# A change to a kernel

A Trainium2 kernel in raw Bass. Each change is traced through the code before it is run; then its result is given, and at the end why.

## The inputs

From the reference program:

~~~python
D_MODEL = 1024
BATCH = 1
SEQ = 1024
DEPTH = 2
DEC_BATCH = 8
DEC_SEQ = 8
PAST_LEN = 8192
PAGE_SIZE = 128
GLA_HEADS = 4
GLA_DK = 32
GLA_DV = 64
GLA_WIDTH = GLA_HEADS * GLA_DV
GLA_LOWRANK = 16
GLA_GATE_TAU = 16.0
GLA_CHUNK = 32
LRU_WIDTH = 256
LRU_BLOCKS = 4
LRU_BLOCK_W = LRU_WIDTH // LRU_BLOCKS
CONV_WIDTH = 4
LRU_C = 8.0
MLA_HEADS = 8
MLA_NOPE = 64
MLA_ROPE = 32
MLA_V = 64
MLA_WIDTH = MLA_HEADS * MLA_V
MLA_Q_LORA = 256
MLA_KV_LORA = 128
ROPE_THETA = 10000.0
ATTN_Q_BLOCK = 128
MIX_WIDTH = GLA_WIDTH + LRU_WIDTH + MLA_WIDTH
D_FF = -(-8 * D_MODEL // (3 * 256)) * 256
DEEPNORM_ALPHA = (2.0 * DEPTH) ** 0.25
DEEPNORM_BETA = (8.0 * DEPTH) ** -0.25
IN_SIZES = (GLA_HEADS * GLA_DK, GLA_HEADS * GLA_DK, GLA_WIDTH, GLA_WIDTH, GLA_LOWRANK,
            LRU_WIDTH, LRU_WIDTH, MLA_Q_LORA, MLA_KV_LORA, MLA_ROPE)
IN_COLS = sum(IN_SIZES)
kernel_name = 'hybrid_gla_rglru_mla_deepnorm_adaln_step'
~~~

The reference program's inputs, by name, type and shape:

~~~text
x_prompt: float32 [1, 1024, 1024]
x_sample: float32 [8, 8, 1024]
c_prompt: float32 [1, 1024]
c_sample: float32 [8, 1024]
state_gla: float32 [2, 8, 4, 32, 64]
state_lru: float32 [2, 8, 256]
state_conv: float32 [2, 8, 3, 256]
cache_ckv: float32 [2, 640, 128, 128]
cache_krope: float32 [2, 640, 128, 32]
page_table: int32 [8, 64]
ln_in_g: float32 [1024]
ln_in_b: float32 [1024]
w_ada: float32 [2, 1024, 6144]
b_ada: float32 [2, 6144]
w_in: float32 [2, 1024, 1712]
gla_w_gate: float32 [2, 16, 128]
gla_b_gate: float32 [2, 128]
gla_norm_g: float32 [2, 64]
lru_conv_w: float32 [2, 4, 256]
lru_conv_b: float32 [2, 256]
lru_w_a: float32 [2, 4, 64, 64]
lru_b_a: float32 [2, 256]
lru_w_x: float32 [2, 4, 64, 64]
lru_b_x: float32 [2, 256]
lru_lambda: float32 [2, 256]
mla_q_norm_g: float32 [2, 256]
mla_w_uq: float32 [2, 256, 8, 96]
mla_kv_norm_g: float32 [2, 128]
mla_w_uk: float32 [2, 128, 8, 64]
mla_w_uv: float32 [2, 128, 8, 64]
w_out: float32 [2, 1024, 1024]
ln1_g: float32 [2, 1024]
ln1_b: float32 [2, 1024]
ffn_w_gu: float32 [2, 1024, 5632]
ffn_w_down: float32 [2, 2816, 1024]
ln2_g: float32 [2, 1024]
ln2_b: float32 [2, 1024]
~~~

## The kernel

This version passes the check below. Parts that the changes do not touch are left out, as marked.

~~~python
from contextlib import ExitStack
import numpy as np
import concourse.bass as bass
from concourse import mybir
F32 = mybir.dt.float32
BF16 = mybir.dt.bfloat16
F32R = mybir.dt.float32r
I32 = mybir.dt.int32
ALU = mybir.AluOpType
ACT = mybir.ActivationFunctionType
AX = mybir.AxisListType
P = 128
# ... lines 13 to 19 left out
T = TP + TS
NBLK = 9
# ... lines 22 to 24 left out
H_GLA, DK, DV = 4, 32, 64
# ... lines 26 to 49 left out
C_CM, C_ONE, C_SM, C_RT, C_RC, C_CS, C_RM, C_SEL, C_II, C_N = 1164, 1292, 1420, 1932, 2220, 3308, 3820, 3828, 3837, 3901
def up(n):
    return -(-n // 32) * 32
def rows(blk):
    return P if blk < SMP else TS
def constants(n_phys):
# ... lines 56 to 60 left out
        same = t[:, None] // ch == t[None, :] // ch
# ... lines 62 to 68 left out
    for h in range(H_GLA):
        c[DK * h:DK * h + DK, C_BD + DV * h:C_BD + DV * h + DV] = 1.0
# ... lines 71 to 92 left out
def build(nc, a, out, n_phys):
    ctx = ExitStack()
    with ctx:
        base0 = -(-nc.sbuf_base // 64) * 64
        def at(name, off, shape, dt=F32):
            return nc.alloc_sbuf_tensor_at(name, shape, dt, offset=base0 + off)[:]
# ... lines 99 to 101 left out
        CST = at("consts", o_c, [P, C_N])
# ... lines 103 to 123 left out
        GQT = at("gqT", o, [P, T]); o += up(T * 4)
# ... lines 125 to 136 left out
        PSUM = ctx.enter_context(nc.psum_tensor("psum", [P, 8, 512], F32))
        def bank(i, n=1):
            return PSUM[:, i:i + n, :].rearrange("p b x -> p (b x)")
        ident = CST[:, C_ID:C_ID + P]
        ones = CST[:, C_ONE:C_ONE + P]
# ... lines 142 to 171 left out
        def bc(ap, n):
            return ap.unsqueeze(len(ap.shape)).to_broadcast(list(ap.shape) + [n])
# ... lines 174 to 222 left out
        def group_norm(name, zr, g_col, b_col, sh, sc, added, rows_at, back_psum):
# ... lines 224 to 245 left out
            def back(pe, g, c):
# ... lines 247 to 254 left out
                for blk in blks[g]:
                    r, t1 = rows(order[blk]), order[blk] * P - t0
                    ins = pe.transpose(back_psum(g, c)[:, t1:t1 + r],
                                       zr(blk)[0:r, c // 4, c % 4 * P:c % 4 * P + P], CST[0:r, C_ID:C_ID + r])
# ... lines 259 to 363 left out
        def of(name, at=None):
# ... lines 365 to 387 left out
        def ada_turn(pe, p):
            for m in (2 * p, 2 * p + 1):
                ins = pe.matmul(bank(7)[:, m * 9:m * 9 + 9], AEV[:, (m % 2) * P:(m % 2) * P + P],
                                CST[:, C_SEL:C_SEL + 9], start=True, stop=True)
# ... lines 392 to 431 left out
        def stage_in():
# ... lines 433 to 445 left out
            with nc.Block() as block:
# ... lines 447 to 497 left out
                def read(eng, par, g):
# ... lines 499 to 511 left out
                    else:
                        t0, w = GROUPS[n]
                        wp = min(t0 + w, TP) - t0
                        if i == 0:
                            ins = put(GQT[:, t0:t0 + w], ps[:, 0:w], DK ** -0.5)
# ... lines 517 to 564 left out
                def _(dve):
# ... lines 566 to 569 left out
                    def kr_rope():
                        v = CST[:, C_RT:C_RT + NBLK * 32].rearrange("p (b x) -> p b x", b=NBLK)
# ... lines 572 to 598 left out
                            ins = dve.scalar_tensor_tensor(dq, dq, RQ[:, 0, blk:blk + 1], GQ, ALU.mult, ALU.mult)
                            if blk == NBLK - 1:
                                ins.then_inc(s_mn, 1)
                    lk = chain(dve, "in_dve")
                    for k in range(KD):
                        dve.wait_ge(s_hh, k + 1)
                        dve.tensor_tensor(HIL[:, k].bitcast(F32R), HT[:, k], HIN[:, k], ALU.subtract).then_inc(s_hl, 1)
                        dve.wait_ge(s_bh, k + 1)
                        dve.tensor_tensor(WBL[:, k].bitcast(F32R), WBR[:, k], wbh(k), ALU.subtract).then_inc(s_bl, 1)
                    for k in range(KD):
                        dve.wait_ge(s_ah, k + 1)
                        dve.tensor_tensor(WAL[:, k].bitcast(F32R), WAR[:, k], WAH[:, k], ALU.subtract).then_inc(s_al, 1)
                    for g in range(len(items)):
                        if g == GT0 - 6:
                            split(0)
                        elif g >= GT0 and (g - GT0) % 3 == 0 and (g - GT0) // 3 + 1 < NT:
                            split((g - GT0) // 3 + 1)
                        if g % 2 == 1:
                            read(dve, 1, g)
                            latent_norm(g)
                @block.gpsimd
                def _(pool):
                    pool.memset(TOKB[TS:P, SMP, :], 0.0).then_inc(s_mz, 1)
                    pool.wait_ge(s_mz, 1)
                    pool.wait_ge(s_mm, GT0)
                    pool.memset(LXP[:, :, 0:3], 0.0)
        LR, XC = HT[:, 0:2], HT[:, 2:4]
        LA = at("lru_a", o_lxp, [P, 2, T])
        o = o_small
        WLRU = at("w_lru", o, [P, 2, 2, P]); o += up(4 * P * 4)
        CVS = at("conv_state", o, [P, 2, SB, 3]); o += up(2 * SB * 3 * 4)
        CVO = at("conv_new", o, [P, 2, 9, 3]); o += up(2 * 27 * 4 + 8)
        H0 = at("lru_h0", o, [P, 2, SB]); o += up(2 * SB * 4)
        HN = at("lru_hn", o, [P, 2, 9]); o += up(72 + 24)
        SPL = at("softplus", o, [P, 2, 2]); o += up(32)
        SP8 = at("softplus8", o, [P, 2]); o += up(32)
        assert o <= r1
        o = r2
        GB = at("log_forget", o, [P, NBLK, P]); o += up(NBLK * P * 4)
        o_gx = o
        GX = at("gla_tmp", o, [P, 5, H_GLA * DV]); o += up(5 * 256 * 4)
        GSQ = at("gla_squares", o_lxp, [P, 6, H_GLA * DV])
# ... lines 641 to 647 stand in the diff
        AM = at("gla_attn", o, [P, 2, H_GLA, P]); o += up(4096)
        SR = at("gla_state_ring", o, [P, 12, DV]); o += up(12 * DV * 4)
        SBD = at("gla_state_blocks", o, [P, 8, 256]); o += up(8 * 1024)
        SSC = at("gla_sample_states", o, [P, SB, DV]); o += up(SB * DV * 4)
        GLT = at("glrT", o, [LOWRANK + 1, T])
        WG = at("gla_w_gate", o + up(T * 4), [LOWRANK + 1, P])
        GN = at("gla_norm_g", o_small + 2880, [P, DV])
        assert o_small + 2880 + 256 <= r1
        LI = [at("lru_i_0", o, [P, T]), at("lru_i_1", o_gx, [P, T])]
        LV = [at("lru_inv_0", o, [P, T]), at("lru_inv_1", o_gx, [P, T])]
        Q2M = at("gla_q_by_seq", o, [P, SB, TS]); o += up(SB * TS * 4)
        K2M = at("gla_k_by_seq", o, [TS, SB, P]); o += up(SB * P * 4)
        GS = at("gla_rms", o, [P, NBLK * H_GLA]); o += up(NBLK * 16)
        assert o <= (end - 1024) // 32 * 32, (o, end)
        def stage_gla():
            s_in, s_si, s_out, s_z, s_g1 = sem("gla_in"), sem("gla_states_in"), sem("gla_stored"), sem("gla_zeroed"), sem("glrT_ones")
            s_li, s_st, s_cv = sem("lru_weights_in"), sem("conv_state_placed"), sem("conv_rows_kept")
            s_xc, s_g, s_r, s_sp, s_l, s_la, s_th, s_lv = (sem(x) for x in (
                "xc_ready", "lru_gate_in_psum", "lru_sigmoid_done", "softplus_done", "decay_log", "decay_exp", "lru_tanh",
                "lru_inverse"))
            s_lf, s_lq, s_ix, s_h, s_ge, s_hn, s_mx, s_ln, s_wg = (sem(x) for x in (
                "lru_factor", "lru_root", "lru_ix", "lru_h", "lru_gelu", "lru_last", "lru_mixed", "lru_log", "gate_weighted"))
            s_gt, s_gc, s_gp, s_a, s_ab = (sem(x) for x in (
                "glrT_in_psum", "glrT_copied", "gate_in_psum", "gate_abs_ln", "log_forget_ready"))
            s_cum, s_cl, s_e, s_f, s_at_, s_am, s_o, s_u, s_uh, s_s, s_bd = (sem(x) for x in (
                "cumulated", "clamped", "gla_exp", "gla_factors", "attn_in_psum", "attn_masked",
                "gla_o_in_psum", "update_in_psum", "update_half_in_psum", "states_ready", "state_blocks_ready"))
            s_oc, s_k2, s_n, s_sq, s_sw, s_og, s_t, s_tc, s_td = (sem(x) for x in (
                "gla_o_copied", "sample_factors", "gla_rms_sum", "gla_rms_root", "gate_silu", "gla_gated", "gla_turned",
                "gla_turn_read_act", "gla_turn_read_dve"))
            s_aw = [sem("w_ada_pair_0_in"), sem("w_ada_pair_1_in")]
# ... lines 679 to 684 stand in the diff
            def chunks(blk):
                return P // GC if blk < SMP else SB
            def gate_rows(g):
                b0, b1 = GCHUNKS[g]
                return (P, (b1 - b0) * P) if g < 2 else (TS, P)
            with nc.Block() as block:
                @block.sync
                def _(sp):
                    sp.dma_start(CVS, of("conv_state")).then_inc(s_li, 16)
                    sp.dma_start(WG[0:LOWRANK], of("gla_w_gate")).then_inc(s_in, 16)
                    sp.dma_start(WG[LOWRANK:LOWRANK + 1], of("gla_b_gate")).then_inc(s_in, 16)
                    sp.dma_start(WLRU, of("w_lru")).then_inc(s_li, 16)
                    sp.dma_start(H0, of("lru_state")).then_inc(s_li, 16)
                    sp.dma_start(GN, of("gla_norm_g").partition_broadcast(P)).then_inc(s_si, 16)
                    sp.dma_start(SSC, of("gla_state")).then_inc(s_si, 16)
                    ada_load(sp, pairs, s_aw, s_aa)
                    sp.wait_ge(s_cv, 1)
                    sp.dma_start(of("conv_out"), CVO).then_inc(s_out, 16)
                    sp.wait_ge(s_hn, 1)
                    sp.dma_start(of("lru_out"), HN).then_inc(s_out, 16)
                    sp.wait_ge(s_s, SMP)
                    sp.dma_start(of("gla_prompt"), SR[:, 4 * SMP % 12]).then_inc(s_out, 16)
                    sp.wait_ge(s_s, NBLK)
                    sp.dma_start(of("gla_sample"), SSC).then_inc(s_out, 16)
                    sp.wait_ge(s_out, 64)
                @block.gpsimd
                def _(pool):
                    pool.memset(GLT, 1.0).then_inc(s_g1, 1)
                    pool.memset(TOKA[TS:P, SMP, :], 0.0).then_inc(s_z, 1)
                    pool.memset(OG[TS:P, SMP, :], 0.0).then_inc(s_z, 1)
# ... lines 715 to 721 stand in the diff
                    lk(pool.tensor_copy(LXS[:, 0, :, 0:3], CVS[:, 0, :, :]))
                    pool.tensor_copy(LXS[:, 1, :, 0:3], CVS[:, 1, :, :]).then_inc(s_st, 1)
                    for c in range(2):
                        lk(pool.tensor_copy(CVO[:, c, 0, :], LXP[:, c, TP:TP + 3]))
                        ins = pool.tensor_copy(CVO[:, c, 1:9, :], LXS[:, c, :, ST:ST + 3])
                        if c == 0:
                            lk(ins)
                    ins.then_inc(s_cv, 1)
                    for c in range(2):
                        pool.wait_ge(s_r, 6 * (c + 1))
                        pool.tensor_tensor(XC[:, c], LI[c], XC[:, c], ALU.mult).then_inc(s_ix, 1)
                    pool.wait_ge(s_sw, 1)
                    pool.wait_ge(s_si, 32)
                    gate = TOKA[:, :, 256:512].rearrange("p b (h v) -> p b h v", h=H_GLA)
                    for h in range(H_GLA):
                        ins = pool.tensor_tensor(gate[:, :, h, :], gate[:, :, h, :],
                                                 GN.unsqueeze(1).to_broadcast([P, NBLK, DV]), ALU.mult)
                    ins.then_inc(s_wg, 1)
                    for c in range(2):
                        pool.wait_ge(s_ge, c + 1)
                        pool.wait_ge(s_h, c + 1)
                        pool.wait_ge(s_hn, 1)
                        pool.tensor_tensor(XC[:, c], LG[:, c], XC[:, c], ALU.mult).then_inc(s_mx, 1)
                @block.tensor
                def _(pe):
                    for g, (b0, b1) in enumerate(GCHUNKS):
                        for b in range(b0, b1):
                            n = rows(b)
                            ins = pe.transpose(bank(g)[0:LOWRANK, (b - b0) * P:(b - b0) * P + n], TOKB[0:n, b, 0:LOWRANK],
                                               CST[0:n, C_ID:C_ID + n])
                        ins.then_inc(s_gt, 1)
                    pe.wait_ge(s_in, 32)
                    for g, (b0, b1) in enumerate(GCHUNKS):
                        pe.wait_ge(s_gc, g + 1)
                        for b in range(b0, b1):
                            n = rows(b)
                            ins = pe.matmul(bank(3 + g)[0:n, (b - b0) * P:(b - b0) * P + P], GLT[:, b * P:b * P + n], WG,
                                            start=True, stop=True)
                        ins.then_inc(s_gp, 1)
                    def cumulate(blk):
                        n, nch = rows(blk), chunks(blk)
                        cg, cl = (C_GP, C_LP) if blk < SMP else (C_GS, C_LS)
                        if blk:
                            pe.wait_ge(s_f, blk)
                        pe.matmul(bank(0)[:, 0:2 * n + nch], GB[0:n, blk, :], CST[0:n, cg:cg + 2 * n + nch],
                                  start=True, stop=True)
                        pe.matmul(bank(1)[0:n, 0:P], CST[0:n, cl:cl + n], GB[0:n, blk, :], start=True, stop=True)
                        pe.transpose(bank(1)[0:n, P:2 * P], GKT[:, blk * P:blk * P + n], ident).then_inc(s_cum, 1)
                    def attend(blk):
                        n = rows(blk)
                        pe.wait_ge(s_f, blk + 1)
                        if blk:
                            pe.wait_ge(s_s, blk)
                            pe.wait_ge(s_am, blk)
                        def update(c):
                            b = slice(GC * c, GC * c + GC)
                            for h in range(H_GLA):
                                k = slice(DK * h, DK * h + DK)
# ... lines 780 to 792 stand in the diff
                        pe.wait_ge(s_k2, 1)
                        for b in range(SB):
                            for h in range(H_GLA):
                                k = slice(DK * h, DK * h + DK)
                                ins = pe.matmul(bank(4)[k, DV * b:DV * b + DV], K2M[:, b, k],
                                                TOKA[0:TS, SMP, DV * h:DV * h + DV], start=True, stop=True)
# ... lines 799 to 805 stand in the diff
                            pe.matmul(bank(3)[0:n, DV * h:DV * h + DV], AM[0:n, blk % 2, h, 0:n],
                                      TOKA[0:n, blk, DV * h:DV * h + DV], start=(h == 0), stop=True,
                                      skip_group_check=True)
                        pe.wait_ge(s_bd, blk + 1)
                        for c in range(nch):
                            if blk < SMP:
                                b = slice(GC * c, GC * c + GC)
                                ins = pe.matmul(bank(3)[b, 0:256], Q2[:, blk % 3, b], SBD[:, blk % 2 * 4 + c, :],
                                                start=False, stop=True, skip_group_check=True)
                            else:
                                ins = pe.matmul(bank(3)[0:n, 0:256], Q2M[:, c, :], SBD[:, c, :], start=False,
                                                stop=True, skip_group_check=True)
                        ins.then_inc(s_o, 1)
                    def turn(g):
                        c, b0, b1 = turns[g]
                        for b in range(b0, b1):
                            n = rows(b)
                            ins = pe.transpose(bank(g % 3)[:, (b - b0) * P:(b - b0) * P + n], OG[0:n, b, c * P:c * P + P],
                                               CST[0:n, C_ID:C_ID + n])
                        ins.then_inc(s_t, 1)
                    def lru_gates(c, w):
                        pe.wait_ge(s_xc, c + 1)
                        for i, (t0, n) in enumerate(GROUPS):
                            k = 6 * c + 3 * w + i
                            if k >= 4:
                                pe.wait_ge(s_r, k - 3)
                            pe.matmul(bank(2 + k % 4)[:, 0:n], WLRU[:, w, c, :], XC[:, c, t0:t0 + n],
                                      start=True, stop=True).then_inc(s_g, 1)
                    def pair(q):
                        ada_pair(pe, pairs, q, s_aw, s_ac, s_aa)
                    pe.wait_ge(s_az, 1)
                    pair(0)
                    pe.wait_ge(s_ab, len(GCHUNKS))
                    cumulate(0)
                    pe.wait_ge(s_li, 48)
                    pair(1)
                    pair(2)
                    for c in range(2):
                        for w in range(2):
                            lru_gates(c, w)
                            pair(3 + 2 * c + w)
                    for s in range(1, NBLK + 2):
                        if s < NBLK:
# ... lines 849 to 857 left out
                            output(s - 2)
                    pe.wait_ge(s_ac, len(pairs))
                    ada_turn(pe, pairs[-1]).then_inc(s_at, 1)
                    for g in range(len(turns)):
                        pe.wait_ge(s_og, 1 if g < 4 else 2)
                        if g >= 3:
                            pe.wait_ge(s_td if (g - 3) % 2 == 0 else s_tc, (g - 3) // 2 + 1)
                        turn(g)
                def turned(eng, copy, par, done):
                    for g in range(par, len(turns), 2):
                        c, b0, b1 = turns[g]
                        w = min(b1 * P, T) - b0 * P
                        eng.wait_ge(s_t, g + 1)
                        copy(HT[:, c, b0 * P:b0 * P + w], bank(g % 3)[:, 0:w]).then_inc(done, 1)
                @block.scalar
                def _(act):
                    lk = chain(act, "gla_act")
                    lk(act.activation(SPL[:, 0, :], PRM[:, Q_LAM:Q_LAM + 2], ACT.Abs))
                    act.wait_ge(s_g1, 1)
                    for g, (b0, b1) in enumerate(GCHUNKS):
                        w = min(b1 * P, T) - b0 * P
                        act.wait_ge(s_gt, g + 1)
                        act.copy(GLT[0:LOWRANK, b0 * P:b0 * P + w], bank(g)[0:LOWRANK, 0:w]).then_inc(s_gc, 1)
                    gx = GX.rearrange("p b x -> p (b x)")
                    def gate_tmp(g):
                        n, w = gate_rows(g)
                        return gx[0:n, GCHUNKS[g][0] * P:GCHUNKS[g][0] * P + w], bank(3 + g)[0:n, 0:w]
                    lk(act.activation(SPL[:, 0, :], SPL[:, 0, :], ACT.Exp, scale=-1.0))
                    for g in range(len(GCHUNKS)):
                        v, ps = gate_tmp(g)
                        act.wait_ge(s_gp, g + 1)
                        ins = act.activation(v, ps, ACT.Abs)
                    lk(ins)
                    for g in range(len(GCHUNKS)):
                        v, _ = gate_tmp(g)
                        ins = act.activation(v, v, ACT.Exp, scale=-1.0)
                    lk(ins)
                    for g in range(len(GCHUNKS)):
                        v, _ = gate_tmp(g)
                        act.activation(v, v, ACT.Ln, bias=1.0).then_inc(s_a, 1)
                    act.activation(SPL[:, 1, :], SPL[:, 0, :], ACT.Ln, bias=1.0).then_inc(s_sp, 1)
                    def blocks_of(blk):
# ... lines 900 to 906 stand in the diff
                            act.wait_ge(s_o, blk - 1)
                        for half in range(1 if blk < SMP else 2):
                            if blk == SMP:
                                act.wait_ge(s_o, SMP - 1 + half)
                            for h in range(H_GLA):
                                k = slice(DK * h, DK * h + DK)
                                if blk < SMP:
                                    ins = act.copy(SBD[k, blk % 2 * 4:blk % 2 * 4 + 4, DV * h:DV * h + DV],
                                                   SR[k, 4 * blk % 12:4 * blk % 12 + 4])
                                else:
                                    ins = act.copy(SBD[k, 4 * half:4 * half + 4, DV * h:DV * h + DV],
                                                   SSC[k, 4 * half:4 * half + 4])
                        ins.then_inc(s_bd, 1)
                    def exps(blk):
                        n, nch = rows(blk), chunks(blk)
                        x = EX[:, blk % 2]
                        if blk >= 2:
                            act.wait_ge(s_f, blk - 1)
                            act.wait_ge(s_s, blk - 1)
                        act.wait_ge(s_cum, blk + 1)
                        act.activation(x[:, 2, 0:n], bank(0)[:, n:2 * n], ACT.Exp)
                        act.activation(EG[:, blk % 2, 0:nch], bank(0)[:, 2 * n:2 * n + nch], ACT.Exp)
                        act.activation(x[0:n, 3, :], bank(1)[0:n, 0:P], ACT.Exp).then_inc(s_e, 1)
                        act.wait_ge(s_cl, blk + 1)
                        act.activation(x[:, 1, 0:n], x[:, 0, 0:n], ACT.Exp, scale=-1.0)
                        act.activation(x[:, 4, 0:n], x[:, 0, 0:n], ACT.Exp).then_inc(s_e, 1)
                    def sigmoids(c, w):
                        dst, b = ((LR[:, c], Q_BA), (LI[c], Q_BX))[w]
                        for i, (t0, n) in enumerate(GROUPS):
                            k = 6 * c + 3 * w + i
                            act.wait_ge(s_g, k + 1)
                            act.activation(dst[:, t0:t0 + n], bank(2 + k % 4)[:, 0:n], ACT.Sigmoid,
                                           bias=PRM[:, b + c:b + c + 1]).then_inc(s_r, 1)
                    def recurrence(s):
                        for c in range(2):
                            if s == 2:
                                act.wait_ge(s_l, c + 1)
                                act.wait_ge(s_cv, 1)
                                act.activation(LA[:, c], LR[:, c], ACT.Exp, scale=-1.0).then_inc(s_la, 1)
                            elif s == 3:
                                act.wait_ge(s_la, c + 1)
                                act.activation(LR[:, c], LR[:, c], ACT.Tanh).then_inc(s_th, 1)
# ... lines 949 to 960 left out
                        if s == 8:
                            act.wait_ge(s_z, 1)
# ... lines 963 to 976 left out
                        if s <= NBLK:
                            for q in range(2 * s + 5, min(2 * s + 7, len(pairs))):
                                if q % 2 == 0:
                                    blocks_of(s - 1)
                                kept(q)
                            if 2 * s + 6 >= len(pairs):
                                blocks_of(s - 1)
                        recurrence(s)
                    for i, (b0, b1) in enumerate(HALVES):
                        v = GS[:, H_GLA * b0:H_GLA * b1]
                        act.wait_ge(s_n, i + 1)
                        act.activation(v, v, ACT.Sqrt, scale=1.0 / DV, bias=EPS[:, 1:2]).then_inc(s_sq, 1)
                    turned(act, act.copy, 1, s_tc)
                @block.vector
                def _(dve):
                    lk = chain(dve, "gla_dve")
                    dve.memset(bank(6)[:, 0:256], 0.0).then_inc(s_az, 1)
                    def conv(c, sample):
                        y, ys = XC[:, c, 0:TP], XC[:, c, TP:T].rearrange("p (b t) -> p b t", b=SB)
                        for kk in range(4):
                            w = PRM[:, Q_CW + 4 * c + kk:Q_CW + 4 * c + kk + 1]
                            x, xs = LXP[:, c, kk:kk + TP], LXS[:, c, :, kk:kk + ST]
                            o_, i_ = (ys, xs) if sample else (y, x)
                            if kk == 0:
                                lk(dve.tensor_scalar(o_, i_, w, PRM[:, Q_CB + c:Q_CB + c + 1], ALU.mult, ALU.add))
                            else:
                                ins = dve.scalar_tensor_tensor(o_, i_, w, o_, ALU.mult, ALU.add)
                                if kk < 3:
                                    lk(ins)
                        ins.then_inc(s_xc, 1) if sample else lk(ins)
                    conv(0, False)
                    dve.wait_ge(s_st, 1)
                    conv(0, True)
                    gx, gb = GX.rearrange("p b x -> p (b x)"), GB.rearrange("p b x -> p (b x)")
                    for g, (b0, b1) in enumerate(GCHUNKS):
                        n, w = gate_rows(g)
                        dve.wait_ge(s_a, g + 1)
                        dve.scalar_tensor_tensor(gb[0:n, b0 * P:b0 * P + w], bank(3 + g)[0:n, 0:w], 0.0,
                                                 gx[0:n, b0 * P:b0 * P + w], ALU.min, ALU.subtract).then_inc(s_ab, 1)
                    dve.wait_ge(s_sp, 1)
                    lk(dve.tensor_scalar(SP8, PRM[:, Q_LAM:Q_LAM + 2], -1.0, 0.0, ALU.mult, ALU.max))
                    lk(dve.tensor_tensor(SP8, SP8, SPL[:, 1, :], ALU.add))
# ... lines 1019 to 1025 stand in the diff
                        dve.wait_ge(s_cum, blk + 1)
                        dve.wait_ge(s_e, 2 * blk + 1)
                        dve.tensor_scalar(x[:, 0, 0:n], bank(0)[:, 0:n], 40.0, -40.0, ALU.min, ALU.max).then_inc(s_cl, 1)
                        if blk >= 2:
                            dve.wait_ge(s_u, blk - 1)
                        if blk >= 3:
                            dve.wait_ge(s_o, blk - 2)
                        dve.tensor_tensor(Q2[:, blk % 3, 0:n], GQT[:, t0:t0 + n], x[:, 2, 0:n], ALU.mult)
                        ins = dve.tensor_tensor(K2[0:n, blk % 2, :], bank(1)[0:n, P:2 * P], x[0:n, 3, :], ALU.mult)
                        if blk == SMP:
                            lk(ins)
                            dve.tensor_tensor(Q2M, Q2[:, blk % 3, 0:n].unsqueeze(1).to_broadcast([P, SB, TS]),
                                              CST[:, C_CS:C_CS + 512].rearrange("p (b t) -> p b t", b=SB), ALU.mult)
                            dve.tensor_tensor(K2M, K2[0:TS, blk % 2, :].unsqueeze(1).to_broadcast([TS, SB, P]),
                                              bc(CST[0:TS, C_RM:C_RM + SB], P), ALU.mult).then_inc(s_k2, 1)
                    def second(blk):
                        n, t0 = rows(blk), blk * P
# ... lines 1043 to 1059 stand in the diff
                        if blk == SMP:
                            dve.wait_ge(s_bd, NBLK)
                            lk(dve.tensor_tensor(SSC, SSC, bc(EG[:, blk % 2, 0:SB], DV), ALU.mult))
                            dve.tensor_tensor(SSC, SSC, bank(4).rearrange("p (b v) -> p b v", b=SB),
                                              ALU.add).then_inc(s_s, 1)
                            return
                        if blk >= 2:
                            dve.wait_ge(s_bd, blk - 1)
                        for c in range(P // GC):
                            k = 4 * blk + c
                            ins = dve.scalar_tensor_tensor(SR[:, (k + 1) % 12, :], SR[:, k % 12, :], EG[:, blk % 2, c:c + 1],
                                                           bank(4 + c % 2)[:, DV * (c // 2):DV * (c // 2) + DV],
                                                           ALU.mult, ALU.add)
                            if c < P // GC - 1:
                                lk(ins)
                        ins.then_inc(s_s, 1)
                        dve.wait_ge(s_s, blk + 1)
                    def keep(blk):
                        n = rows(blk)
                        dve.wait_ge(s_o, blk + 1)
                        dve.tensor_copy(OG[0:n, blk, :], bank(3)[0:n, 0:256]).then_inc(s_oc, 1)
                    def squares(i):
                        b0, b1 = HALVES[i]
                        dve.wait_ge(s_oc, b1)
                        x = (GX if i else GSQ)[:, 0:b1 - b0, :]
                        if i == 0:
                            dve.wait_ge(s_hn, 1)
                        lk(dve.tensor_tensor(x, OG[:, b0:b1], OG[:, b0:b1], ALU.mult))
                        dve.tensor_reduce(GS[:, H_GLA * b0:H_GLA * b1], x.rearrange("p b (h v) -> p (b h) v", h=H_GLA),
                                          AX.X, ALU.add).then_inc(s_n, 1)
                    def gated(i):
                        b0, b1 = HALVES[i]
                        v = GS[:, H_GLA * b0:H_GLA * b1]
                        o4 = OG[:, b0:b1].rearrange("p b (h v) -> p (b h) v", h=H_GLA)
                        dve.wait_ge(s_sq, i + 1)
                        if i == 0:
                            dve.wait_ge(s_wg, 1)
                        lk(dve.reciprocal(v, v))
                        lk(dve.tensor_tensor(o4, o4, bc(v, DV), ALU.mult))
                        dve.tensor_tensor(OG[:, b0:b1], OG[:, b0:b1], TOKA[:, b0:b1, 256:512], ALU.mult).then_inc(s_og, 1)
                    def recurrence(s):
                        for c in range(2):
# ... lines 1102 to 1174 left out
        def stage_mla_prompt():
            s_inw, s_inv, s_inq = sem("w_uk_in"), sem("w_uv_in"), sem("w_uq_in")
            s_out, s_z = sem("mla_rows_stored"), sem("mla_zeroed")
# ... lines 1178 to 1219 left out
            with nc.Block() as block:
# ... lines 1221 to 1233 left out
                def _(pool):
                    lk = chain(pool, "mla_pool")
                    pool.memset(QRB, 0.0).then_inc(s_z, 2)
                    pool.wait_ge(s_z, 2)
# ... lines 1238 to 1241 left out
                    for n, i in enumerate(on_pool):
# ... lines 1243 to 1249 left out
                        if g == 2:
# ... lines 1251 to 1256 left out
                            ins.then_inc(s_z, 1)
                @block.tensor
                def _(pe):
                    for g, (kind, i, c) in enumerate(turns):
# ... lines 1261 to 1267 left out
                        elif kind == "k":
                            for x, b in enumerate(blocks(i)):
                                ins = pe.transpose(bank(g % 8)[0:ROPE, x * P:x * P + rows(b)], KRN[0:rows(b), b, :],
                                                   CST[0:rows(b), C_ID:C_ID + rows(b)])
                        else:
                            lo = B_KV if kind == "c" else B_DQ + c * P
                            for x, b in enumerate(blocks(i)):
                                ins = pe.transpose(bank(g % 8)[:, x * P:x * P + rows(b)], TOKB[0:rows(b), b, lo:lo + P],
                                                   CST[0:rows(b), C_ID:C_ID + rows(b)])
# ... lines 1277 to 1372 left out
                    pe.wait_ge(s_z, 2 + H)
# ... lines 1374 to 1451 left out
                def _(dve):
# ... lines 1453 to 1456 left out
                    def read(i):
# ... lines 1458 to 1473 left out
                        if hp >= 2 and n == 2:
                            dve.wait_ge(s_z, 2 + 2 * (hp - 1) + f)
                        dve.tensor_tensor(QT[64:96, s, t0:t0 + w], ps[64:96, 0:w],
                                          CST[64:96, C_RC + t0:C_RC + t0 + w], ALU.mult)
                        dve.tensor_tensor(RTMP[64:96, 0:w], ps[96:128, 0:w],
                                          CST[96:128, C_RC + t0:C_RC + t0 + w], ALU.mult).then_inc(s_pd, 1)
# ... lines 1480 to 1514 left out
                    dve.tensor_tensor(SNEW.rearrange("p b q -> p (b q)"), bank(7)[0:TS, :],
                                      CST[0:TS, C_SM:C_SM + 512], ALU.add).then_inc(s_nc, 1)
# ... lines 1517 to 1544 left out
        def stage_mla_sample():
# ... lines 1546 to 1553 left out
            s_f, s_fp, s_fw, s_fo, s_fk, s_w, s_wc = (sem(x) for x in (
# ... lines 1555 to 1566 left out
            with nc.Block() as block:
# ... lines 1568 to 1591 left out
                def _(pe):
# ... lines 1593 to 1605 left out
                    def scores(s):
# ... lines 1607 to 1612 left out
                        for i, (q, k) in enumerate(((QRH, R4H), (QRL, R4H), (QRH, R4L))):
                            for y in range(2):
                                r = slice(64 * y, 64 * y + 64)
# ... lines 1616 to 1646 left out
                    for b in range(SB):
                        ins = pe.transpose(bank(7)[0:TS, b * TS:b * TS + TS], SN2[:, b, :], CST[0:TS, C_ID:C_ID + TS])
# ... lines 1649 to 1666 left out
                    pe.wait_ge(s_f, 1)
                    pe.transpose(bank(1)[:, 0:SB], HMX[:, 2, :], CST[0:SB, C_ID:C_ID + SB]).then_inc(s_fp, 1)
                    pe.wait_ge(s_f, 2)
                    pe.matmul(bank(2)[0:64, 0:SB], CST[:, C_II:C_II + 64], FND[:, 1, :], start=True, stop=True)
                    pe.matmul(bank(2)[64:P, 0:SB], CST[:, C_II:C_II + 64], FND[:, 1, :], start=True,
                              stop=True).then_inc(s_fp, 1)
                    pe.wait_ge(s_f, 3)
                    for b in range(SB):
                        ins = pe.matmul(bank(5)[:, b * 64:b * 64 + 64], ACC[:, b, :], CST[:, C_II:C_II + 64],
# ... lines 1676 to 1729 left out
                def _(dve):
# ... lines 1731 to 1783 left out
                    dve.tensor_tensor(HMX[:, 2].rearrange("p (f q) -> p f q", f=2),
                                      HMX[:, 1, 0:64].unsqueeze(1).to_broadcast([SB, 2, 64]),
                                      HMX[:, 0].rearrange("p (f q) -> p f q", f=2), ALU.subtract).then_inc(s_f, 1)
                    dve.wait_ge(s_fw, 1)
                    dve.tensor_tensor(FND[:, 1, :], LTD, FND[:, 0, :], ALU.mult).then_inc(s_f, 1)
# ... lines 1789 to 1791 left out
                    dve.tensor_tensor(ACC, ACC, bc(FND[:, 0, :], L), ALU.mult).then_inc(s_f, 1)
# ... lines 1793 to 1903 left out
        def stage_out_ffn():
# ... lines 1905 to 1916 left out
            s_um, s_uh, s_ul = (sem(x) for x in ("ffn_act_ready", "ffn_act_rounded", "ffn_act_rest"))
# ... lines 1918 to 1935 left out
            with nc.Block() as block:
# ... lines 1937 to 2114 left out
                def _(act):
# ... lines 2116 to 2149 left out
                    def act_rounded(m, h):
# ... lines 2151 to 2153 left out
                        act.copy(UH[:, f, w * h:w * h + w].bitcast(F32R), UR[:, f, w * h:w * h + w]).then_inc(s_uh, 1)
# ... lines 2155 to 2272 left out
                def _(dve):
                    lk, lk2 = chain(dve, "out_dve"), chain(dve, "ffn_dve")
                    if final:
                        dve.tensor_tensor(GBD, ident.unsqueeze(1).to_broadcast([P, 16, P]), bc(PRM[:, Q_LN2G:Q_LN2G + 16], P),
# ... lines 2277 to 2331 left out
                    def tail_rest(h):
                        v = slice(4 * h, 4 * h + 4)
                        dve.wait_ge(s_dh, KD * (NQ - 1) + h + 1)
                        dve.tensor_tensor(WLL[:, v].bitcast(F32R), WLR[:, v], WLH[:, v], ALU.subtract).then_inc(s_dl, 1)
                    def act_rest(m, h):
                        w = HALVES[m // NF][0][1]
                        f, v = m - PAIRS[PART[m]][0], slice(w * h, w * h + w)
                        dve.wait_ge(s_uh, 2 * m + h + 1)
                        dve.tensor_tensor(UL[:, f, v].bitcast(F32R), UR[:, f, v], UH[:, f, v],
                                          ALU.subtract).then_inc(s_ul, 1)
                    def acts_rest(m):
                        f = m - PAIRS[PART[m]][0]
                        v = slice(0, 2 * HALVES[m // NF][0][1])
                        dve.wait_ge(s_uh, 2 * m + 2)
# ... lines 2346 to 2351 left out
                    def step(m, i):
# ... lines 2353 to 2372 left out
                        if i == 3:
                            dve.wait_ge(s_u3, m + 1)
                            dve.tensor_tensor(UTS[:, 2:4, 0:w], p.unsqueeze(1).to_broadcast([P, 2, w]), UTS[:, 1:4:2, 0:w],
# ... lines 2376 to 2551 left out
        def stage_start():
# ... lines 2553 to 2556 left out
            s_eps, s_cv, s_cp, s_ct, s_z = (sem(x) for x in (
# ... lines 2558 to 2573 left out
            with nc.Block() as block:
                @block.sync
                def _(sp):
                    sp.dma_start(CROW, a["c_rows"]).then_inc(s_cr, 16)
                    sp.dma_start(CST[:, 0:P], a["consts"][:, 0:P]).then_inc(s_id, 16)
# ... lines 2579 to 2582 left out
                    sp.dma_start(CST[:, C_SEL:C_N], a["consts"][:, C_SEL:C_N]).then_inc(s_sel, 16)
# ... lines 2584 to 2589 left out
                    sp.dma_start(CST[:, P:C_SEL], a["consts"][:, P:C_SEL]).then_inc(s_rest, 16)
# ... lines 2591 to 2624 left out
                def _(pe):
                    pe.wait_ge(s_id, 16)
                    pe.wait_ge(s_cv, 1)
                    for c in range(KD):
                        ins = pe.transpose(bank(4)[:, c * 9:c * 9 + 9], SROW[:, c * P:c * P + P], CST[0:9, C_ID:C_ID + 9])
                    ins.then_inc(s_cp, 1)
                    pe.wait_ge(s_ct, 1)
                    pe.wait_ge(s_z, 1)
# ... lines 2633 to 2637 left out
                    def back(g):
# ... lines 2639 to 2642 left out
                        for t in range(t0, t0 + w, P):
                            r_ = min(P, t0 + w - t)
                            ins = pe.transpose(back_bank(g)[:, t - t0:t - t0 + r_], Z[0:r_, t // P, c * P:c * P + P],
                                               CST[0:r_, C_ID:C_ID + r_])
# ... lines 2647 to 2654 left out
                    for j in range(NA1):
                        pe.wait_ge(s_row, j + 1)
                        for m in range(4 * j, 4 * j + 4):
                            ins = pe.matmul(bank(4)[:, m * 9:m * 9 + 9], AV1[:, j, (m % 4) * P:(m % 4) * P + P],
                                            CST[:, C_SEL:C_SEL + 9], start=True, stop=True)
                    ins.then_inc(s_done, 1)
                @block.vector
                def _(dve):
# ... lines 2663 to 2665 left out
                    dve.memset(bank(0, NA1), 0.0).then_inc(s_z, 1)
# ... lines 2667 to 2713 left out
                    dve.tensor_copy(BC, CST[:, C_CM:C_CM + P])
# ... lines 2715 to 2722 left out
def kernel(**inputs):
# ... lines 2724 to 2799 left out
    gla_s = np.moveaxis(g["gla_sample"], 2, 1).reshape(DEPTH, SB, H_GLA, DK, DV)
    return (
        g["y_prompt"][None], g["y_sample"].reshape(SB, ST, D),
        g["gla_prompt"].reshape(DEPTH, 1, H_GLA, DK, DV), gla_s,
# ... lines 2804 to 2807 left out
~~~

## The check

Each version is built for the chip and then run in the instruction-level simulator with its race detector on. The run must end, and the outputs must be finite and agree with the reference within bounds. A version can fail by a data race, a semaphore race, a deadlock, NaN or inf, wrong values, a read of memory that it has not written, or a refusal by the build. The simulator fills memory that was never written with NaN and refuses most reads of bytes that still belong to an earlier tile.

## Change 1, to the kernel above

~~~diff
--- before.py
+++ after.py
@@ -641,7 +641,7 @@
         OG = at("gla_o", o, [P, NBLK, H_GLA * DV]); o += up(NBLK * 256 * 4)
         EX = at("gla_exps", o, [P, 2, 5, P]); o += up(10 * P * 4)
         EG = at("gla_chunk_decay", o, [P, 2, 8]); o += up(64)
-        QB = at("gla_q_blocks", o, [P, 2, H_GLA, P]); o += up(1024 * 4)
+        QP = at("gla_q_prime", o, [P, 2, P]); o += up(1024)
         KP = at("gla_k_prime", o, [P, 2, P]); o += up(1024)
         Q2 = at("gla_q_inter", o, [P, 3, P]); o += up(1536)
         K2 = at("gla_k_inter", o, [P, 2, P]); o += up(1024)
@@ -679,6 +679,7 @@
             s_aa, s_ac, s_at, s_av = sem("ada_rows_in_psum"), sem("ada_rows_kept"), sem("ada_turned"), sem("ada_ready")
             s_az = sem("ada_bank_zero")
             pairs = range(M_G1 // 2 if layer[0] == DEPTH - 1 else 0, ADA_PAIRS)
+            ATT = PSUM[:, 2:4, 256:512].rearrange("p b (j t) -> p b j t", j=2)
             HALVES = [(0, 6), (6, NBLK)]
             turns = [(c, b0, b1) for b0, b1 in ((0, 4), (4, 6), (6, NBLK)) for c in range(2)]
             GCHUNKS = [(0, 4), (4, 8), (8, NBLK)]
@@ -715,7 +716,6 @@
                     pool.wait_ge(s_g1, 1)
                     pool.wait_ge(s_z, 2)
                     pool.memset(SR[:, 0, :], 0.0)
-                    pool.memset(QB, 0.0).then_inc(s_z, 1)
                     pool.memset(SBD, 0.0).then_inc(s_z, 1)
                     pool.wait_ge(s_li, 48)
                     lk = chain(pool, "lru_pool")
@@ -780,13 +780,21 @@
                                 ins = pe.matmul(bank(4 + c % 2)[k, DV * (c // 2):DV * (c // 2) + DV], K2[b, blk % 2, k],
                                                 TOKA[b, blk, DV * h:DV * h + DV], start=True, stop=True)
                             return ins
+                        def score(h):
+                            k = slice(DK * h, DK * h + DK)
+                            return pe.matmul(ATT[0:n, h % 2, h // 2, 0:n], KP[k, blk % 2, 0:n], QP[k, blk % 2, 0:n],
+                                             start=True, stop=True)
+                        if blk >= 2:
+                            pe.wait_ge(s_oc, blk - 1)
                         if blk < SMP:
                             update(0)
-                            update(1).then_inc(s_uh, 1)
-                        pe.matmul(bank(2)[0:n, 0:H_GLA * n].rearrange("s (h t) -> s h t", h=H_GLA), KP[:, blk % 2, 0:n],
-                                  QB[:, blk % 2, :, 0:n], start=True, stop=True).then_inc(s_at_, 1)
+                            update(1)
+                        score(0)
+                        score(1).then_inc(s_uh, 1)
+                        pe.wait_ge(s_uh, blk + 1)
+                        score(2)
+                        score(3).then_inc(s_at_, 1)
                         if blk < SMP:
-                            pe.wait_ge(s_uh, blk + 1)
                             update(2)
                             update(3).then_inc(s_u, 1)
                             return
@@ -799,7 +807,7 @@
                         ins.then_inc(s_u, 1)
                     def output(blk):
                         n, nch = rows(blk), chunks(blk)
-                        pe.wait_ge(s_am, blk + 1)
+                        pe.wait_ge(s_am, min(blk + 2, NBLK))
                         if blk:
                             pe.wait_ge(s_oc, blk)
                         for h in range(H_GLA):
@@ -900,7 +908,7 @@
                         if blk < SMP:
                             act.wait_ge(s_s, blk + 1)
                         if blk == 0:
-                            act.wait_ge(s_z, 4)
+                            act.wait_ge(s_z, 3)
                         if blk == SMP:
                             act.wait_ge(s_si, 32)
                         elif blk >= 2:
@@ -1019,7 +1027,7 @@
                     lk(dve.tensor_scalar(SP8, SP8, LRU_C, None, ALU.mult))
                     conv(1, False)
                     conv(1, True)
-                    dve.wait_ge(s_z, 4)
+                    dve.wait_ge(s_z, 3)
                     def first(blk):
                         n, t0 = rows(blk), blk * P
                         x = EX[:, blk % 2]
@@ -1043,17 +1051,13 @@
                         x = EX[:, blk % 2]
                         dve.wait_ge(s_e, 2 * blk + 2)
                         dve.tensor_tensor(KP[:, blk % 2, 0:n], GKT[:, t0:t0 + n], x[:, 1, 0:n], ALU.mult)
-                        for h in range(H_GLA):
-                            b = slice(DK * h, DK * h + DK)
-                            ins = dve.tensor_tensor(QB[b, blk % 2, h, 0:n], GQT[b, t0:t0 + n], x[b, 4, 0:n], ALU.mult)
-                        ins.then_inc(s_f, 1)
+                        dve.tensor_tensor(QP[:, blk % 2, 0:n], GQT[:, t0:t0 + n], x[:, 4, 0:n], ALU.mult).then_inc(s_f, 1)
                     def mask(blk):
                         n = rows(blk)
                         cm = C_MP if blk < SMP else C_MS
                         dve.wait_ge(s_at_, blk + 1)
-                        dve.tensor_tensor(AM[0:n, blk % 2, :, 0:n],
-                                          bank(2)[0:n, 0:H_GLA * n].rearrange("s (h t) -> s h t", h=H_GLA),
-                                          CST[0:n, cm:cm + n].unsqueeze(1).to_broadcast([n, H_GLA, n]),
+                        dve.tensor_tensor(AM[0:n, blk % 2, :, 0:n].rearrange("s (j b) t -> s b j t", b=2), ATT[0:n, :, :, 0:n],
+                                          CST[0:n, cm:cm + n].unsqueeze(1).unsqueeze(1).to_broadcast([n, 2, 2, n]),
                                           ALU.mult).then_inc(s_am, 1)
                     def states(blk):
                         dve.wait_ge(s_u, blk + 1)
~~~

### Trace

1. Hunks in order.
- `QB` (4096 bytes per partition) becomes `QP` [P, 2, P] (1024 bytes), so later GLA buffers move down 3072 bytes.
- New name `ATT` = `PSUM[:, 2:4, 256:512]`, shape [128, 2, 2, 128]: upper halves of banks 2 and 3.
- Pool loses the QB memset and one `s_z` increment.
- `attend` gets four `score(h)` matmuls, a wait on `s_oc`, and a moved `s_uh` increment and wait.
- `output` waits for `s_am` at `min(blk + 2, NBLK)`.
- Two `s_z` waits go from 4 to 3.
- `second` writes QP with one op; `mask` reads ATT in a 4-D form.

2. Space. The region shrinks, and the closing assert on `o` has more room. Could the shift break an alias? `GLT`, `LI[0]`, `LV[0]` and `Q2M` all start at the same later `o` and move together; `LI[1]` stays at `o_gx`, before QP. The shifted buffers remain within the old GLA extent. Closed for the printed layout.

3. `s_z`. The increments are now TOKA memset 1, OG memset 2, SBD memset 3, the last behind `pool.wait_ge(s_z, 2)`. `blocks_of(0)` and the DVE wait ask for 3, which is the total. The printed `act.wait_ge(s_z, 1)` is still met. Does QP need zeros, as QB did? QB held off-head zeros because the contraction ran over 128 rows. Now `k = slice(DK * h, DK * h + DK)` contracts 32 rows only, so no zeros are read.

4. Score values. For h = 0, 1, 2, 3 the rows are 0-31, 32-63, 64-95, 96-127; targets are bank 2 column 256, bank 3 column 256, bank 2 column 384, bank 3 column 384. Operands start at 0/32/64/96 and outputs at partition 0. N is 128 or 64, inside one bank. Stationary `KP[k, .., 0:n]` gives keys on partitions, moving QP gives queries on columns: the same [s, t] form as before. `QP[:, blk % 2, 0:n]` is written on all 128 partitions before `s_f` increments, and `attend` waits `s_f >= blk + 1`. In the sample block n = 64, and only 0:64 is written and read.

5. Row tiles. The PSUM page of the Trainium skill says that matmuls of different row tiles must not write one bank at the same time. Scores 0 and 2 share bank 2; 1 and 3 share bank 3. Does anything hold 2 back? `score(1).then_inc(s_uh, 1)` followed by `pe.wait_ge(s_uh, blk + 1)`: matmuls complete in program order, so score(1) done means score(0), update(0) and update(1) done. This same wait protects banks 4 and 5 for update(2) and update(3), whose own old wait was removed. Count: one increment per block including blk = 8, so the values are 1, 2, ..., 9 and the waits match. Block 8 has no updates before; its K2M matmuls use one row range and bank 4, behind `s_s >= 8`.

6. Bank 3 is now shared by scores and by `output`. Printed ordering hints: `output(s - 2)` ends step s; attend(s - 1) fits inside the same step, though its call line is left out. Take blk = 2 (s = 3): the last output was output(0). `pe.wait_ge(s_oc, 1)` means keep(0) has read bank 3, so score(1) meets neither that read nor output's writes. Then output(1) waits `s_am >= 3`, so mask(2) has finished reading both banks before PE writes bank 3. At blk = 0 and 1 no output has yet run; attend(1) waits `s_am >= 1`, mask(0). At the end, output(7) waits 9 and output(8) waits min(10, 9) = 9, met by mask(8). No collision between mask or keep and a PE write.

7. Written bits. score(1) and score(3) with start=True clear bits of all of bank 3, and `output` accumulates there with start=False. Is an output group open in between? The `s_oc` wait puts the previous group's end before score(1); the next one begins with h == 0 start=True after the mask. score(2) clears score(0)'s bits but not its data, and nothing accumulates on it. The data stay correct.

8. First use of bank 3 in attend(0). Sigmoid k = 9 reads bank 3, k = 10 and 11 read banks 4 and 5, which attend(0) also wrote before the change. Whatever orders bank 5 after k = 11 orders k = 9 too, as ACT is a FIFO. The gate reads of banks 3 to 5 end with `s_ab`, which PE awaits before cumulate(0). The calls in between are left out.

9. Mask shapes. Out `"s (j b) t -> s b j t", b=2` puts head h = 2j + b at [b, j]; ATT holds head h at [h % 2, h // 2]. They agree. CST goes to [n, 2, 2, n] by two broadcast axes. Each operand has three free dims: out steps 128, 256, 1; in0 512, 128, 1. The skill's scalar-operand page gives tensor_tensor three 3-D patterns, and the partition comes separately from dim 0. Only in0 lies in PSUM, and reading several banks in one instruction is allowed on trn2. Legal.

10. Buffer reuse. QP and KP at blk % 2 are rewritten in second(blk) after `first(blk)` waited `s_u >= blk - 1`; attend(blk - 2) increments `s_u` after its scores. AM: mask(blk) writes slot blk % 2, last read by output(blk - 2); attend(blk) waited `s_oc >= blk - 1`, which follows that output. Q2 has three slots and SBD is guarded by `s_o`; both still hold.

11. Deadlock by the new waits. output(blk) needs mask(blk + 1), which needs attend(blk + 1); attend precedes output in a step. attend(blk + 1) needs keep(blk - 1), needing output(blk - 1), issued a step earlier and needing mask(blk). The chain descends. On DVE, mask(blk) must come before keep(blk - 1), and keep(blk - 2) before mask(blk). For the tail: states(8) waits `s_bd >= 9`; blocks_of(8) waits `s_o >= 8`, output(7), which waits mask(8). So mask(8) must stand before states(8) on DVE. The order mask(s - 1), states(s - 1), keep(s - 2) satisfies all three. The DVE loop is left out; no printed line contradicts that order, and `s_at_` is raised before `s_u` in `attend`.

12. Weighing. No printed line yields a fault. The riskiest new access is the scores' write to bank 3, shared with output, keep and mask; `pe.wait_ge(s_oc, blk - 1)` and `min(blk + 2, NBLK)` close it, with `s_uh` separating the row tiles. The remaining doubt is a deadlock if the unseen DVE order puts a keep or states before its mask. A pass is expected.

Verdict before the run: it passes the check (chance of passing: 80 in 100).

### Result

The version passed the check. It also gave the right result on a Trainium2 chip.

## Why change 1 passed

A near version failed with a data race:

~~~text
PsumBankConflict: PSUM bank conflict (core 0): PE WRITE(psum) and the earlier PE WRITE(psum) both use PSUM bank 2, partitions 0-31, and nothing orders them: the earlier instruction is PE instruction #1115 and engine PE is only synchronized with PE instructions through #1093. PSUM collision: two Tensor Engine matmuls from different row tiles (stationary operands at SBUF partitions 0 and 32, tiling mode 32x128) write the same PSUM bank quadrant (partitions 0-127 and 0-127) without ordering. The PE array runs different row tiles of one tiling mode concurrently; on trn2 this is NRT error 1004 (PSUM_COLLISION) at 4 or more fp32 columns per matmul and silently wrong sums at 1-2 columns.
[cut]
~~~

From that version to this one (the hunks that bear on the fault; one other is left out):

~~~diff
--- before.py
+++ after.py
@@ -680,4 +680,5 @@
             s_az = sem("ada_bank_zero")
             pairs = range(M_G1 // 2 if layer[0] == DEPTH - 1 else 0, ADA_PAIRS)
+            ATT = PSUM[:, 2:4, 256:512].rearrange("p b (j t) -> p b j t", j=2)
             HALVES = [(0, 6), (6, NBLK)]
             turns = [(c, b0, b1) for b0, b1 in ((0, 4), (4, 6), (6, NBLK)) for c in range(2)]
@@ -780,14 +781,19 @@
                                                 TOKA[b, blk, DV * h:DV * h + DV], start=True, stop=True)
                             return ins
+                        def score(h):
+                            k = slice(DK * h, DK * h + DK)
+                            return pe.matmul(ATT[0:n, h % 2, h // 2, 0:n], KP[k, blk % 2, 0:n], QP[k, blk % 2, 0:n],
+                                             start=True, stop=True)
+                        if blk >= 2:
+                            pe.wait_ge(s_oc, blk - 1)
                         if blk < SMP:
                             update(0)
-                            update(1).then_inc(s_uh, 1)
-                        for h in range(H_GLA):
-                            k = slice(DK * h, DK * h + DK)
-                            ins = pe.matmul(bank(2)[0:n, h * n:h * n + n], KP[k, blk % 2, 0:n], QP[k, blk % 2, 0:n],
-                                            start=True, stop=True)
-                        ins.then_inc(s_at_, 1)
+                            update(1)
+                        score(0)
+                        score(1).then_inc(s_uh, 1)
+                        pe.wait_ge(s_uh, blk + 1)
+                        score(2)
+                        score(3).then_inc(s_at_, 1)
                         if blk < SMP:
-                            pe.wait_ge(s_uh, blk + 1)
                             update(2)
                             update(3).then_inc(s_u, 1)
@@ -802,5 +808,5 @@
                     def output(blk):
                         n, nch = rows(blk), chunks(blk)
-                        pe.wait_ge(s_am, blk + 1)
+                        pe.wait_ge(s_am, min(blk + 2, NBLK))
                         if blk:
                             pe.wait_ge(s_oc, blk)
~~~

The easiest place to break it is the split of one 128-row score matmul into four matmuls on 32 rows each, with stationary operands at partitions 0, 32, 64 and 96. These are different row tiles. The PSUM page and the message give the rule: nothing on the chip keeps two row tiles of one tiling mode from writing one bank quadrant at the same time, so software must order them.

In the near version, all four wrote `bank(2)[0:n, h * n:h * n + n]` with no wait between them. The message shows it: bank 2, stationary operands at partitions 0 and 32, and PE synchronized with itself only through #1093 while the earlier write is #1115. The pair is likely heads 0 and 1 of one block; the block is not named.

Here `ATT[0:n, h % 2, h // 2, 0:n]` puts heads 0 and 1 in banks 2 and 3. `score(1).then_inc(s_uh, 1)` followed by `pe.wait_ge(s_uh, blk + 1)` holds heads 2 and 3 until those writes are complete. The same wait still separates `update(0)` from `update(2)` in bank 4, and `update(1)` from `update(3)` in bank 5.

Bank 3 is also the output bank. `pe.wait_ge(s_oc, blk - 1)` and `pe.wait_ge(s_am, min(blk + 2, NBLK))` keep scores, mask reads and output writes apart. No chip run of the near version is shown.

The trace in hindsight. The forecast was right. Step 5 decided it: it asked what holds head 2 behind head 0 in bank 2 and found the `s_uh` wait. The pair in the near version's message, with operands at partitions 0 and 32, is removed by the bank split whose targets step 4 lists; the wait orders the pairs that still share a bank. Step 6 closed the new sharing of bank 3, and its recounted waits agree: `output(7)` and `output(8)` both wait for 9. Steps 6 and 11 rested on the left-out order of calls on PE and DVE, and step 8 on the left-out calls before `attend(0)`. The pass settles the deadlock doubt of step 11 for this build, and the correct chip result agrees.

To carry over. When a full-height matmul is split into matmuls on different 32-row slices, list the bank and quadrants each one writes and find, for every pair of row tiles in one bank quadrant, the completion wait or explicit drain between them. If a second bank is taken to avoid the clash, also trace that bank's other writers and readers.
